# Order of the tensor engine's work in the last step of each head in stage_m: the last prompt query block's output product and the decode head-pick matmuls

A Trainium2 kernel in raw Bass, reviewed for correctness before it was run.

## The reference

~~~python
import math
import jax, jax.numpy as jnp
from jax import lax
import numpy as np
D_MODEL = 2048
BATCH = 1
SEQ = 512
DEPTH = 1
DEC_BATCH = 8
DEC_SEQ = 1
PAST_LEN = 2048
PAGE_SIZE = 128
ATTN_V_DIM = 128
ATTN_HEADS = (D_MODEL // 2) // ATTN_V_DIM
ATTN_QK_DIM = ATTN_V_DIM // 2
ATTN_WIDTH = ATTN_HEADS * ATTN_V_DIM
QK_WIDTH = ATTN_HEADS * 2 * ATTN_QK_DIM
SSM_WIDTH = D_MODEL - ATTN_WIDTH
SSM_CH = 16
SSM_GROUPS = SSM_WIDTH // SSM_CH
SSM_STATE = 64
MIX_WIDTH = ATTN_WIDTH + SSM_WIDTH
IN_WIDTH = 2 * QK_WIDTH + ATTN_WIDTH + SSM_WIDTH
DT_MIN = 1e-3
DT_MAX = 1e-1
PEER_HEADS = 8
PEER_TOPK = 16
PEER_NKEYS = 128
PEER_EXPERTS = PEER_NKEYS * PEER_NKEYS
PEER_QDIM = 256
PEER_HALF = PEER_QDIM // 2
PEER_BLOCK = 128
Q_BLOCK = 128
ROPE_THETA = 10000.0
EPS = 1e-6
NEG_INF = -1e30
kernel_name = 'hybrid_diffattn_s5_peer_decode_step'
def rmsnorm(x, g):
    xf = x.astype(jnp.float32)
    y = xf * lax.rsqrt(jnp.mean(xf * xf, axis=-1, keepdims=True) + EPS) * g.astype(jnp.float32)
    return y.astype(x.dtype)
def rope(x, pos):
    half = ATTN_QK_DIM // 2
    inv = 1.0 / (ROPE_THETA ** (jnp.arange(half, dtype=jnp.float32) * 2.0 / ATTN_QK_DIM))
    ang = pos.astype(jnp.float32)[:, None] * inv[None, :]
    c = jnp.cos(ang)[:, None, None, :]
    s = jnp.sin(ang)[:, None, None, :]
    xf = x.astype(jnp.float32)
    x1, x2 = xf[..., :half], xf[..., half:]
    return jnp.concatenate([x1 * c - x2 * s, x2 * c + x1 * s], axis=-1).astype(x.dtype)
def diff_attend(q, k, v, q_pos, k_pos, lam, g_sub, lam_init):
    b, tq = q.shape[0], q.shape[1]
    qb = min(Q_BLOCK, tq)
    nq = -(-tq // qb)
    pad = nq * qb - tq
    qp = jnp.pad(q, ((0, 0), (0, pad), (0, 0), (0, 0), (0, 0)))
    pp = jnp.pad(q_pos, (0, pad), mode='edge')
    q_blocks = qp.reshape(b, nq, qb, ATTN_HEADS, 2, ATTN_QK_DIM).swapaxes(0, 1)
    p_blocks = pp.reshape(nq, qb)
    kf = k.astype(jnp.float32)
    vf = v.astype(jnp.float32)
    scale = ATTN_QK_DIM ** -0.5
    def one_block(args):
        qi, pi = args
        s = jnp.einsum('bqhcd,bkhcd->bchqk', qi.astype(jnp.float32), kf) * scale
        mask = pi[:, None] >= k_pos[None, :]
        s = jnp.where(mask, s, NEG_INF)
        p = jax.nn.softmax(s, axis=-1)
        w = p[:, 0] - lam * p[:, 1]
        return jnp.einsum('bhqk,bkhd->bqhd', w, vf)
    o = lax.map(one_block, (q_blocks, p_blocks))
    o = o.swapaxes(0, 1).reshape(b, nq * qb, ATTN_HEADS, ATTN_V_DIM)[:, :tq]
    o = o * lax.rsqrt(jnp.mean(o * o, axis=-1, keepdims=True) + EPS)
    o = o * g_sub.astype(jnp.float32) * (1.0 - lam_init)
    return o.reshape(b, tq, ATTN_WIDTH)
def s5_scan(u, h0_re, h0_im, a_re, a_im, log_dt, b_re, b_im, c_re, c_im, d):
    uf = u.astype(jnp.float32)
    are = a_re.astype(jnp.float32)
    aim = a_im.astype(jnp.float32)
    dt = jnp.exp(log_dt.astype(jnp.float32))[:, None]
    mag = jnp.exp(are * dt)
    lr = mag * jnp.cos(aim * dt)
    li = mag * jnp.sin(aim * dt)
    den = are * are + aim * aim
    zr = lr - 1.0
    fr = (zr * are + li * aim) / den
    fi = (li * are - zr * aim) / den
    br = b_re.astype(jnp.float32)
    bi = b_im.astype(jnp.float32)
    bbar_re = fr[..., None] * br - fi[..., None] * bi
    bbar_im = fr[..., None] * bi + fi[..., None] * br
    bu_re = jnp.einsum('btgc,gpc->btgp', uf, bbar_re)
    bu_im = jnp.einsum('btgc,gpc->btgp', uf, bbar_im)
    al_re = jnp.broadcast_to(lr, bu_re.shape)
    al_im = jnp.broadcast_to(li, bu_im.shape)
    def combine(e1, e2):
        a1r, a1i, b1r, b1i = e1
        a2r, a2i, b2r, b2i = e2
        return (a1r * a2r - a1i * a2i,
                a1r * a2i + a1i * a2r,
                a2r * b1r - a2i * b1i + b2r,
                a2r * b1i + a2i * b1r + b2i)
    cum_r, cum_i, hr, hi = lax.associative_scan(combine, (al_re, al_im, bu_re, bu_im), axis=1)
    h0r = h0_re.astype(jnp.float32)[:, None]
    h0i = h0_im.astype(jnp.float32)[:, None]
    hr = hr + cum_r * h0r - cum_i * h0i
    hi = hi + cum_r * h0i + cum_i * h0r
    y = (jnp.einsum('btgp,gcp->btgc', hr, c_re.astype(jnp.float32))
         - jnp.einsum('btgp,gcp->btgc', hi, c_im.astype(jnp.float32))
         + d.astype(jnp.float32) * uf)
    b, t = u.shape[0], u.shape[1]
    return y.reshape(b, t, SSM_WIDTH), hr[:, -1], hi[:, -1]
def peer(h, w_q, sub_keys, u_tab, v_tab):
    n, dm = h.shape
    nb = -(-n // PEER_BLOCK)
    pad = nb * PEER_BLOCK - n
    hb_all = jnp.pad(h, ((0, pad), (0, 0))).reshape(nb, PEER_BLOCK, dm)
    keys = sub_keys.astype(jnp.float32)
    def block(hb):
        q = (hb @ w_q).astype(jnp.float32).reshape(PEER_BLOCK, PEER_HEADS, 2, PEER_HALF)
        s = jnp.einsum('thcd,hckd->thck', q, keys)
        s1, i1 = lax.top_k(s[:, :, 0], PEER_TOPK)
        s2, i2 = lax.top_k(s[:, :, 1], PEER_TOPK)
        ncand = PEER_TOPK * PEER_TOPK
        cand_s = (s1[..., :, None] + s2[..., None, :]).reshape(PEER_BLOCK, PEER_HEADS, ncand)
        cand_i = (i1[..., :, None] * PEER_NKEYS + i2[..., None, :]).reshape(PEER_BLOCK, PEER_HEADS, ncand)
        top_s, top_p = lax.top_k(cand_s, PEER_TOPK)
        idx = jnp.take_along_axis(cand_i, top_p, axis=-1)
        gate = jax.nn.softmax(top_s, axis=-1)
        u = u_tab[idx]
        act = jax.nn.gelu(jnp.einsum('thkd,td->thk', u, hb).astype(jnp.float32))
        v = v_tab[idx].astype(jnp.float32)
        return jnp.einsum('thk,thkd->td', gate * act, v).astype(h.dtype)
    return lax.map(block, hb_all).reshape(nb * PEER_BLOCK, dm)[:n]
def decoder_layer(x, pos, past_k, past_v, k_pos, h0_re, h0_im, lp, lam_init):
    b, t, _ = x.shape
    h = rmsnorm(x, lp['g_mix'])
    z = h @ lp['w_in']
    q, k, v, u = jnp.split(z, [QK_WIDTH, 2 * QK_WIDTH, 2 * QK_WIDTH + ATTN_WIDTH], axis=-1)
    q = rope(q.reshape(b, t, ATTN_HEADS, 2, ATTN_QK_DIM), pos)
    k = rope(k.reshape(b, t, ATTN_HEADS, 2, ATTN_QK_DIM), pos)
    v = v.reshape(b, t, ATTN_HEADS, ATTN_V_DIM)
    if past_k is None:
        k_all, v_all = k, v
    else:
        k_all = jnp.concatenate([past_k.astype(k.dtype), k], axis=1)
        v_all = jnp.concatenate([past_v.astype(v.dtype), v], axis=1)
    lam = (jnp.exp(jnp.sum(lp['lq1'].astype(jnp.float32) * lp['lk1'].astype(jnp.float32)))
           - jnp.exp(jnp.sum(lp['lq2'].astype(jnp.float32) * lp['lk2'].astype(jnp.float32)))
           + lam_init)
    attn = diff_attend(q, k_all, v_all, pos, k_pos, lam, lp['g_sub'], lam_init)
    y, hr, hi = s5_scan(u.reshape(b, t, SSM_GROUPS, SSM_CH), h0_re, h0_im,
                        lp['a_re'], lp['a_im'], lp['log_dt'], lp['b_re'], lp['b_im'],
                        lp['c_re'], lp['c_im'], lp['d'])
    y = jax.nn.gelu(y)
    y = y * jax.nn.sigmoid(y @ lp['w_glu'].astype(jnp.float32) + lp['b_glu'].astype(jnp.float32))
    mix = jnp.concatenate([attn.astype(x.dtype), y.astype(x.dtype)], axis=-1)
    x = x + mix @ lp['w_out']
    h2 = rmsnorm(x, lp['g_ffn'])
    x = x + peer(h2.reshape(b * t, D_MODEL), lp['pq'], lp['pk'], lp['pu'], lp['pv']).reshape(b, t, D_MODEL)
    k_rows = k.reshape(b, t, ATTN_HEADS, 2 * ATTN_QK_DIM)
    return x, k_rows, v, hr, hi
def setup_inputs(seed: int = 0) -> dict:
    key = jax.random.key(seed)
    ks = jax.random.split(key, 32)
    f32 = jnp.float32
    n_pages = PAST_LEN // PAGE_SIZE
    n_used = DEC_BATCH * n_pages
    n_pool = n_used + (n_used + 3) // 4
    nrm = lambda k, shape, s: jax.random.normal(k, shape, f32) * s
    page_table = jax.random.permutation(ks[0], n_pool)[:n_used].reshape(DEC_BATCH, n_pages).astype(jnp.int32)
    a_im_base = math.pi * jnp.arange(SSM_STATE, dtype=f32)
    return {
        'x_prompt': nrm(ks[1], (BATCH, SEQ, D_MODEL), 1.0),
        'x_sample': nrm(ks[2], (DEC_BATCH, DEC_SEQ, D_MODEL), 1.0),
        'cache_k': nrm(ks[3], (DEPTH, n_pool, PAGE_SIZE, ATTN_HEADS, 2 * ATTN_QK_DIM), 1.0),
        'cache_v': nrm(ks[4], (DEPTH, n_pool, PAGE_SIZE, ATTN_HEADS, ATTN_V_DIM), 1.0),
        'state_ssm_re': nrm(ks[5], (DEPTH, DEC_BATCH, SSM_GROUPS, SSM_STATE), 0.5),
        'state_ssm_im': nrm(ks[6], (DEPTH, DEC_BATCH, SSM_GROUPS, SSM_STATE), 0.5),
        'page_table': page_table,
        'g_mix': 1.0 + nrm(ks[7], (DEPTH, D_MODEL), 0.02),
        'w_in': nrm(ks[8], (DEPTH, D_MODEL, IN_WIDTH), D_MODEL ** -0.5),
        'lambda_q1': nrm(ks[9], (DEPTH, ATTN_QK_DIM), 0.1),
        'lambda_k1': nrm(ks[10], (DEPTH, ATTN_QK_DIM), 0.1),
        'lambda_q2': nrm(ks[11], (DEPTH, ATTN_QK_DIM), 0.1),
        'lambda_k2': nrm(ks[12], (DEPTH, ATTN_QK_DIM), 0.1),
        'g_sub': 1.0 + nrm(ks[13], (DEPTH, ATTN_V_DIM), 0.02),
        'ssm_a_re': -0.5 + nrm(ks[14], (DEPTH, SSM_GROUPS, SSM_STATE), 0.01),
        'ssm_a_im': a_im_base + nrm(ks[15], (DEPTH, SSM_GROUPS, SSM_STATE), 0.01),
        'ssm_log_dt': jax.random.uniform(ks[16], (DEPTH, SSM_GROUPS), f32, math.log(DT_MIN), math.log(DT_MAX)),
        'ssm_b_re': nrm(ks[17], (DEPTH, SSM_GROUPS, SSM_STATE, SSM_CH), (2 * SSM_CH) ** -0.5),
        'ssm_b_im': nrm(ks[18], (DEPTH, SSM_GROUPS, SSM_STATE, SSM_CH), (2 * SSM_CH) ** -0.5),
        'ssm_c_re': nrm(ks[19], (DEPTH, SSM_GROUPS, SSM_CH, SSM_STATE), (2 * SSM_STATE) ** -0.5),
        'ssm_c_im': nrm(ks[20], (DEPTH, SSM_GROUPS, SSM_CH, SSM_STATE), (2 * SSM_STATE) ** -0.5),
        'ssm_d': nrm(ks[21], (DEPTH, SSM_GROUPS, SSM_CH), 1.0),
        'w_glu': nrm(ks[22], (DEPTH, SSM_WIDTH, SSM_WIDTH), SSM_WIDTH ** -0.5),
        'b_glu': nrm(ks[23], (DEPTH, SSM_WIDTH), 0.01),
        'w_out': nrm(ks[24], (DEPTH, MIX_WIDTH, D_MODEL), MIX_WIDTH ** -0.5),
        'g_ffn': 1.0 + nrm(ks[25], (DEPTH, D_MODEL), 0.02),
        'peer_w_q': nrm(ks[26], (DEPTH, D_MODEL, PEER_HEADS * PEER_QDIM), D_MODEL ** -0.5),
        'peer_sub_keys': nrm(ks[27], (DEPTH, PEER_HEADS, 2, PEER_NKEYS, PEER_HALF), PEER_HALF ** -0.5),
        'peer_u': nrm(ks[28], (DEPTH, PEER_EXPERTS, D_MODEL), D_MODEL ** -0.5),
        'peer_v': nrm(ks[29], (DEPTH, PEER_EXPERTS, D_MODEL), PEER_HEADS ** -0.5),
        'g_final': 1.0 + nrm(ks[30], (D_MODEL,), 0.02),
    }
def reference(x_prompt, x_sample, cache_k, cache_v, state_ssm_re, state_ssm_im, page_table,
              g_mix, w_in, lambda_q1, lambda_k1, lambda_q2, lambda_k2, g_sub,
              ssm_a_re, ssm_a_im, ssm_log_dt, ssm_b_re, ssm_b_im, ssm_c_re, ssm_c_im, ssm_d,
              w_glu, b_glu, w_out, g_ffn, peer_w_q, peer_sub_keys, peer_u, peer_v, g_final):
    bp, tp = x_prompt.shape[0], x_prompt.shape[1]
    bs, ts = x_sample.shape[0], x_sample.shape[1]
    n_pages = page_table.shape[1]
    past_len = n_pages * PAGE_SIZE
    pos_p = jnp.arange(tp)
    pos_s = past_len + jnp.arange(ts)
    kpos_s = jnp.concatenate([jnp.arange(past_len), pos_s])
    h0_zero = jnp.zeros((bp, SSM_GROUPS, SSM_STATE), jnp.float32)
    xp, xs = x_prompt, x_sample
    kp_l, vp_l, rp_l, ip_l, ks_l, vs_l, rs_l, is_l = [], [], [], [], [], [], [], []
    for l in range(DEPTH):
        lam_init = 0.8 - 0.6 * math.exp(-0.3 * l)
        lp = {'g_mix': g_mix[l], 'w_in': w_in[l], 'lq1': lambda_q1[l], 'lk1': lambda_k1[l],
              'lq2': lambda_q2[l], 'lk2': lambda_k2[l], 'g_sub': g_sub[l],
              'a_re': ssm_a_re[l], 'a_im': ssm_a_im[l], 'log_dt': ssm_log_dt[l],
              'b_re': ssm_b_re[l], 'b_im': ssm_b_im[l], 'c_re': ssm_c_re[l], 'c_im': ssm_c_im[l],
              'd': ssm_d[l], 'w_glu': w_glu[l], 'b_glu': b_glu[l], 'w_out': w_out[l],
              'g_ffn': g_ffn[l], 'pq': peer_w_q[l], 'pk': peer_sub_keys[l],
              'pu': peer_u[l], 'pv': peer_v[l]}
        xp, kp, vp, rp, ip = decoder_layer(xp, pos_p, None, None, pos_p, h0_zero, h0_zero, lp, lam_init)
        pk = cache_k[l][page_table].reshape(bs, past_len, ATTN_HEADS, 2, ATTN_QK_DIM)
        pv = cache_v[l][page_table].reshape(bs, past_len, ATTN_HEADS, ATTN_V_DIM)
        xs, kn, vn, rn, inn = decoder_layer(xs, pos_s, pk, pv, kpos_s,
                                            state_ssm_re[l], state_ssm_im[l], lp, lam_init)
        kp_l.append(kp); vp_l.append(vp); rp_l.append(rp); ip_l.append(ip)
        ks_l.append(kn); vs_l.append(vn); rs_l.append(rn); is_l.append(inn)
    y_prompt = rmsnorm(xp, g_final)
    y_sample = rmsnorm(xs, g_final)
    return (y_prompt, y_sample,
            jnp.stack(kp_l), jnp.stack(vp_l), jnp.stack(rp_l), jnp.stack(ip_l),
            jnp.stack(ks_l), jnp.stack(vs_l), jnp.stack(rs_l), jnp.stack(is_l))
_drawn_inputs = setup_inputs
def setup_inputs(seed=0):
    import zlib
    import numpy as np
    out = dict(_drawn_inputs(seed))
    spreads = {}
    factors = {'lambda_q1': 3.535,
     'lambda_k1': 7.322,
     'g_sub': 3.034,
     'ssm_a_re': 15.479,
     'b_glu': 58.352,
     'g_final': 7.629,
     'lambda_k2': 4.169,
     'g_ffn': 4.123}
    for name, (base, spread) in spreads.items():
        noise = np.random.default_rng([zlib.crc32(name.encode()), seed]).standard_normal(out[name].shape)
        drawn = base * np.exp(spread * noise) if base else spread * noise
        out[name] = __import__('jax').numpy.asarray(drawn.astype(out[name].dtype))
    for name, factor in factors.items():
        out[name] = (out[name] * factor).astype(out[name].dtype)
    return out
~~~

## The kernel before

This version passed the check below.

Parts that the change does not touch are left out, as marked.

~~~python
from contextlib import ExitStack
import math
import numpy as np
import concourse.bass as bass
from concourse import mybir
F32 = mybir.dt.float32
F32R = mybir.dt.float32r
I32 = mybir.dt.int32
U32 = mybir.dt.uint32
ALU = mybir.AluOpType
ACT = mybir.ActivationFunctionType
AX = mybir.AxisListType
ds = bass.ds
P = 128
D = 2048
KT = D // P
NS, NT = 8, 512
T = NS + NT
HALVES = ((0, 264), (264, 256))
H = 8
PAST, PAGE = 2048, 128
NPG = PAST // PAGE
N_IN, N_GLU, N_OUT, N_PQ, N_EXP = 32, 4, 16, 16, 128
U_GLU = N_IN
U_OUT = U_GLU + N_GLU
U_PQ = U_OUT + N_OUT
U_EXP_U = U_PQ + N_PQ
U_EXP_V = U_EXP_U + N_EXP
N_UNITS = U_EXP_V + N_EXP
EPS = 1e-6
G = 64
GP = G // 2
CH, NST = 16, 64
CL = 8
NCH = NT // CL
# ... lines 36 to 49 left out
def common(nc, ctx, ins, outs):
# ... lines 51 to 65 left out
    m.sem = lambda n: ctx.enter_context(nc.semaphore(n))
# ... lines 67 to 76 left out
    m.acc = ctx.enter_context(nc.psum_tensor("acc", [P, 2, 2, 512], F32))
    m.aux = ctx.enter_context(nc.psum_tensor("aux", [P, 4, 512], F32))
# ... lines 79 to 91 left out
def split_lo(m, pool, u, s):
    pool.wait_ge(m.hi_done, u + 1)
    pool.tensor_tensor(m.wl[s][:, :, :], m.raw[s][:, :, :], m.wh[s][:, :, :].bitcast(F32), ALU.subtract).then_inc(m.lo_done, 1)
def unit_matmuls(m, pe, u, s, rhs_hi, rhs_lo, acc_slot, k_range=range(KT), first=True, wait_k=None, out=None):
    pe.wait_ge(m.lo_done, u + 3)
    pe.wait_ge(m.acc_free, u + 1)
# ... lines 98 to 115 left out
N_Q = N_U = N_K = N_V = 8
U_U, U_K, U_V = N_Q, N_Q + N_U, N_Q + N_U + N_K
CHP = 4
NCK = NS * NPG // CHP
RING = 3
# ... lines 121 to 124 left out
def stage_a(nc, m, ins, outs):
# ... lines 126 to 140 left out
    with nc.Block() as block:
# ... lines 142 to 261 left out
        def _(dve):
# ... lines 263 to 328 left out
            for t in range(U_U, U_K):
                plain(t, True)
            dve.wait_ge(lam_exps, 1)
            dve.tensor_tensor(m.lam[:, 4:5], m.lam[:, 3:4], m.lam[:, 2:3], ALU.subtract).then_inc(lam_done, 1)
# ... lines 333 to 338 left out
TAU_HI = 6.28125
TAU_MID = 0.0019350051879882812
TAU_LO = 2 * math.pi - TAU_HI - TAU_MID
MAGIC = 1.5 * 2.0 ** 23
QP = 4
PPQ = GP // QP
NC = NCH + NS
# ... lines 346 to 349 left out
VR = 6
HW = H * P // 2
PV_STEPS = ((0, 5), (5, 9), (9, 13), (13, 16))
E_MADE = {0: 0, 1: 1, 2: 2, 3: 3}
E_SLOT = {2: 0, 3: 1, 4: 2, 5: 3}
QQ_MADE = {7: (0, 0), 8: (0, 1), 9: (1, 0), 10: (1, 1), 22: (2, 0), 23: (2, 1), 25: (3, 0), 26: (3, 1)}
ROWS_SLOT = {10: 0, 14: 1, 26: 2, 33: 3}
SHIFT_SLOT = {12: 0, 16: 1, 28: 2, 35: 3}
FIX_SLOT = {18: (1, 2), 19: (3, 4)}
Y_SLOT = {21: 0, 24: 1, 31: 2, 38: 3}
TURN_SLOT = {22: 0, 25: 1, 32: 2, 39: 3}
GELU_SLOT = 41
GELU_HI = {42: 0, 43: 1}
GELU_LO = {43: 0, 44: 1, 45: 2, 46: 3}
GLU_SPLIT = {45: N_IN, 46: N_IN + 1}
RING_E = {q: 8 * q for q in range(QP)}
RING_ROWS = {0: 32, 1: 36, 2: 56, 3: 68}
RING_Y = {0: 40, 1: 48, 2: 60, 3: 72}
RING_TURN = {0: 44, 1: 52, 2: 64, 3: 76}
SB = 8
FIXED_HERE = 4
def stage_m(nc, m, ins, outs):
# ... lines 372 to 386 left out
    qt = at("qt", [P, PPQ, 9, CH])
    wtk = at("wtk", [P, NPG, NS * H]); wb = at("wb", [P, NPG, 32]); pvs = at("pvs", [P, HW])
    a1 = at("a1", [P, 2, GP]); a2 = at("a2", [P, 2, GP]); hn2 = at("hn2", [P, NS, 2, GP])
    st = at("stt", [P, 2, 2, 8]); vsel = at("vsel", [P, H])
    m.top = m.x0
    e = [at(f"e{j}", [P, 2, PPQ, CL, CH]) for j in range(2)]; et = at("et", [P, 2, PPQ, P]); tr2 = at("tr2", [P, PPQ, CL, CH]); tr = at("tr", [P, GP * CH])
# ... lines 393 to 408 left out
    S = {n: sem("m_" + n) for n in ("params_in bc_in state_in masks_in consts_in new_token_in ug_zero ug_in exps_ready exponents_ready sines_ready angles_ready powers_ready input_matrix_ready row_ready "
                                    "e_made steps_ready carried corrected lambda_exps lambda_sums new_products new_score max_ready softmax_exps columns_ready weights_done weights_kept new_weight chain_v chain_p "
                                    "ring_mm ring_kept states_done samples_done qq_done tz_zero shift_in first_added scored peaked exps turned turn_kept scaled weighed out_done out_kept "
                                    "page_used sums_kept picked pick_kept wb_ready state_out").split()}
    q_in = [sem(f"m_qin{j}") for j in range(2)]
    vp_in = [sem(f"m_vpin{j}") for j in range(VR)]
# ... lines 415 to 430 left out
    with nc.Block() as block:
        @block.sync
        def _(sp):
# ... lines 434 to 436 left out
            sp.dma_start(cm[:, :], ins["cmask"][:, :]).then_inc(S["masks_in"], 16)
            sp.dma_start(cmk[:, :], ins["causal"][:, :]).then_inc(S["consts_in"], 16)
            sp.dma_start(vsel[:, :], ins["vsel"][:, :]).then_inc(S["consts_in"], 16)
            sp.dma_start(vnew[:, :, :], m.vT[:, :, 0:NS].rearrange("h p b -> p h b")).then_inc(S["new_token_in"], 16)
            def load_page(i):
# ... lines 442 to 496 left out
        def _(act):
# ... lines 498 to 508 left out
            act.wait_ge(S["params_in"], 48)
            act.activation(f(3), f(2), ACT.Exp).then_inc(S["exps_ready"], 1)
            act.wait_ge(S["exponents_ready"], 1)
            act.activation(f(6), f(4), ACT.Exp).then_inc(S["exps_ready"], 1)
            act.wait_ge(S["angles_ready"], 1)
            act.activation(f(9), f(7), ACT.Sin).then_inc(S["sines_ready"], 1)
            act.activation(f(10), f(8), ACT.Sin).then_inc(S["sines_ready"], 1)
            for slot, (h, step) in enumerate(slots):
                s = h % 2
                if step == 0:
                    act.wait_ge(S["turned"], h + 1)
                    if h >= 2:
                        act.wait_ge(S["out_done"], 4 * (h - 1))
                    act.activation(vtok[:, s, :, :].rearrange("p a b -> p (a b)"), m.aux[:, 0, :], ACT.Copy).then_inc(S["turn_kept"], 1)
                if step < 4:
                    q, it = step, 4 * h + step
                    act.wait_ge(S["peaked"], it + 1)
                    if it >= 2:
                        act.wait_ge(S["weighed"], it - 1)
                    for c in range(2):
                        act.activation(ex[:, q % 2, c, 0:128 * (q + 1)], m.acc[:, 0, c, 0:128 * (q + 1)], ACT.Exp, bias=st[:, q % 2, c, 1:2], scale=0.125,
                                       accum_out=st[:, q % 2, c, 2:3]).then_inc(S["exps"], 1)
                if 1 <= step <= 4:
                    q, it = step - 1, 4 * h + step - 1
                    act.wait_ge(S["weighed"], it + 1)
                    if it >= 2:
                        act.wait_ge(S["out_done"], it - 1)
                    act.activation(wT[:, q % 2, 0:q + 1, :].rearrange("p a b -> p (a b)"), m.aux[:, 0, 0:128 * (q + 1)], ACT.Copy).then_inc(S["turn_kept"], 1)
                if step >= 2:
                    q, it = step - 2, 4 * h + step - 2
                    act.wait_ge(S["out_done"], it + 1)
                    act.activation(ot[:, h, NS + 128 * q:NS + 128 * q + 128], m.aux[:, 1, 0:128], ACT.Copy).then_inc(S["out_kept"], 1)
                if step == 4:
                    act.wait_ge(S["page_used"], NPG * (h + 1))
                    if h >= 1:
                        act.wait_ge(S["picked"], h)
                    act.activation(pvs[:, :], m.aux[:, 2, :], ACT.Copy).then_inc(S["sums_kept"], 1)
                if step == 5:
                    act.wait_ge(S["picked"], h + 1)
                    act.activation(ot[:, :, h], m.aux[:, 1, 256:256 + H], ACT.Copy).then_inc(S["pick_kept"], 1)
                if step == 5 and h + 2 < H:
                    act.wait_ge(S["out_done"], 4 * h + 4)
                    load_head(h + 2)
                if slot in E_SLOT:
                    q = E_SLOT[slot]
                    r = RING_E[q]
                    for n in range(4):
                        keep(r + n, et[:, n // 2, 4 * (n % 2):4 * (n % 2) + 4, :].rearrange("p a b -> p (a b)"), ring(r + n)).then_inc(S["ring_kept"], 1)
                    for n in range(4):
                        g0 = PPQ * q + 4 * (n % 2)
                        src = ring(r + 4 + n)[:, 0:4 * NC].rearrange("p (g n) -> p g n", g=4)
                        dst = hv[:, :, n // 2, g0:g0 + 4].rearrange("p n g -> p g n")
                        keep(r + 4 + n, vs[:, :, n // 2, g0:g0 + 4].rearrange("p n g -> p g n"), src[:, :, 0:NS])
                        act.activation(dst[:, :, 1:NCH], src[:, :, NS:NC - 1], ACT.Copy)
                        act.activation(dst[:, :, NC:NC + 1], src[:, :, NC - 1:NC], ACT.Copy).then_inc(S["ring_kept"], 1)
                if slot in ROWS_SLOT:
                    q = ROWS_SLOT[slot]
                    if q >= 1:
                        act.wait_ge(S["shift_in"], 16 * CL * q)
                    else:
                        act.wait_ge(S["ring_mm"], RING_E[QP - 1] + 8)
                    for n in range(4):
                        keep(RING_ROWS[q] + n, km[:, in_bank(n), :], ring(RING_ROWS[q] + n)[0:CH, :].rearrange("p (a b) -> p a b", b=P)).then_inc(S["ring_kept"], 1)
                if slot in SHIFT_SLOT:
                    q = SHIFT_SLOT[slot]
                    act.wait_ge(S["first_added"], q + 1)
                    act.wait_ge(S["tz_zero"], 2)
                    if q >= 2:
                        act.wait_ge(S["ring_mm"], RING_Y[q - 2] + 4)
                    for j in range(CL):
                        act.dma_start(tz[q % 2][CH * j:CH * j + CH, :, CH * (CL - 1 - j):P], km[:, :, 0:CH * (j + 1)]).then_inc(S["shift_in"], 16)
                if slot in Y_SLOT:
                    q = Y_SLOT[slot]
                    if q >= 1:
                        act.wait_ge(S["ring_mm"], RING_TURN[q - 1] + 4)
                    for n in range(4):
                        keep(RING_Y[q] + n, ys[:, n // 2, :, n % 2:n % 2 + 7:2, :].rearrange("p s a c -> p a s c"), ring(RING_Y[q] + n)[0:NC, :].rearrange("p (a s c) -> p a s c", a=4, s=CL)).then_inc(S["ring_kept"], 1)
                if slot in TURN_SLOT:
                    q = TURN_SLOT[slot]
                    for n in range(4):
                        tile, s0 = 2 * q + n // 2, 4 * (n % 2)
                        src = ring(RING_TURN[q] + n)[:, 0:4 * NC].rearrange("p (s n) -> p s n", s=4)
                        dst = yg[:, tile, NS:T].rearrange("p (n s) -> p s n", s=CL)
                        x = keep(RING_TURN[q] + n, dst[:, s0:s0 + 4, :], src[:, :, 0:NCH])
                        if s0 == 0:
                            x = act.activation(yg[:, tile, 0:NS], src[:, 0, NCH:NC], ACT.Copy)
                        x.then_inc(S["ring_kept"], 1)
                if slot == GELU_SLOT:
                    act.wait_ge(S["ring_kept"], RING_TURN[QP - 1] + 4)
                    for tile in range(8):
                        act.activation(yg[:, tile, :], yg[:, tile, :], ACT.Gelu_apprx_tanh).then_inc(m.gelu_ready, 1)
                if slot in GELU_HI:
                    for tile in range(4 * GELU_HI[slot], 4 * GELU_HI[slot] + 4):
                        act.wait_ge(m.gelu_ready, tile + 1)
                        act.activation(gh[:, tile, :], yg[:, tile, :], ACT.Copy).then_inc(m.gelu_hi, 1)
                if slot in GLU_SPLIT:
                    split_hi(m, act, GLU_SPLIT[slot], GLU_SPLIT[slot] % 2, U_GLU // 2)
        @block.tensor
        def _(pe):
            def use(r):
                if r >= 3:
                    pe.wait_ge(S["ring_kept"], r - 2)
                return ring(r)
            pe.wait_ge(S["new_products"], 1)
            pe.matmul(m.acc[:, 1, 0, 0:1], qk2[:, :, :, :].rearrange("p a b n -> p (a b n)"), m.ones[:, 0:1], start=True, stop=True).then_inc(S["new_score"], 1)
            for slot, (h, step) in enumerate(slots):
                s = h % 2
                if step == 0:
                    pe.wait_ge(q_in[s], 48 * (h // 2 + 1))
                if step < 4:
                    q, it = step, 4 * h + step
                    if it >= 1:
                        pe.wait_ge(S["exps"], 2 * it)
                    for c in range(2):
                        mm = pe.matmul(m.acc[:, 0, c, 0:128 * (q + 1)], qkv[64 * c:64 * c + 64, s, 0, 128 * q:128 * q + 128],
                                       qkv[64 * c:64 * c + 64, s, 1, 0:128 * (q + 1)], start=True, stop=True)
                    mm.then_inc(S["scored"], 1)
                if slot == 0:
                    pe.wait_ge(S["columns_ready"], 1)
                    pe.wait_ge(S["softmax_exps"], 2)
                    for j in range(NPG):
                        mm = pe.matmul(m.acc[:, 1, j // 8, 64 * (j % 8):64 * (j % 8) + 64], stT[:, P * j:P * j + P], mm_[:, :], start=True, stop=True)
                        if j % 8 == 7:
                            mm.then_inc(S["weights_done"], 1)
                    pe.matmul(m.aux[:, 3, 0:64], stT[:, PAST:PAST + 1].broadcast_to([P, P]), mm_[:, :], start=True, stop=True).then_inc(S["new_weight"], 1)
                if step == 0:
                    if h >= 1:
                        pe.wait_ge(S["turn_kept"], 5 * h)
                    for kb in range(4):
                        mm = pe.transpose(m.aux[:, 0, 128 * kb:128 * kb + 128], qkv[:, s, 2, 128 * kb:128 * kb + 128], m.ident[:, :])
                    mm.then_inc(S["turned"], 1)
                if 1 <= step <= 4:
                    q, it = step - 1, 4 * h + step - 1
                    pe.wait_ge(S["scaled"], it + 1)
                    pe.wait_ge(S["turn_kept"], 5 * h + 1 + q)
                    for kb in range(q + 1):
                        for c in range(2):
                            mm = pe.matmul(m.aux[:, 0, 128 * kb:128 * kb + 128], ex[:, q % 2, c, 128 * kb:128 * kb + 128], dg[:, q % 2, c, :],
                                           start=(c == 0), stop=(c == 1))
                    mm.then_inc(S["weighed"], 1)
                if step == 5:
                    pe.wait_ge(S["sums_kept"], h + 1)
                    pe.wait_ge(S["consts_in"], 32)
                    pe.wait_ge(S["out_kept"], 4 * h + 3)
                    for i in range(H // 2):
                        mm = pe.matmul(m.aux[:, 1, 256 + i:256 + H:4], pvs[:, P * i:P * i + P], vsel[:, i:H:4], start=True, stop=True, skip_group_check=True)
                    mm.then_inc(S["picked"], 1)
                if step >= 2:
                    q, it = step - 2, 4 * h + step - 2
                    if step == 2 and h >= 1:
                        pe.wait_ge(S["pick_kept"], h)
                    pe.wait_ge(S["turn_kept"], 5 * h + 2 + q)
                    if it >= 1:
                        pe.wait_ge(S["out_kept"], it)
                    for kb in range(q + 1):
                        mm = pe.matmul(m.aux[:, 1, 0:128], vtok[:, s, kb, :], wT[:, q % 2, kb, :], start=(kb == 0), stop=(kb == q))
                    mm.then_inc(S["out_done"], 1)
                if step < 4:
                    if step == 0:
                        pe.wait_ge(S["wb_ready"], h + 2)
                        if h >= 1:
                            pe.wait_ge(S["sums_kept"], h)
                    for j in range(*PV_STEPS[step]):
                        i = NPG * h + j
                        pe.wait_ge(vp_in[i % VR], 16 * (i // VR + 1))
                        for half in range(2):
                            c0 = 64 * half + 32 * (j % 2)
                            mm = pe.matmul(m.aux[c0:c0 + 32, 2, 0:HW], wb[:, j, :], vr[i % VR][:, HW * half:HW * half + HW], start=(j < 2), stop=(j >= NPG - 2))
                        mm.then_inc(S["page_used"], 1)
                if slot in E_SLOT:
                    q = E_SLOT[slot]
                    r = RING_E[q]
                    pe.wait_ge(S["weights_kept"], 3)
                    pe.wait_ge(S["e_made"], 2 * q + 2)
                    for n in range(4):
                        o = use(r + n)
                        for a in range(4):
                            mm = pe.transpose(o[:, P * a:P * a + P], e[q % 2][:, n // 2, 4 * (n % 2) + a, :, :].rearrange("p j c -> p (j c)"), m.ident[:, :])
                        mm.then_inc(S["ring_mm"], 1)
                    pe.wait_ge(S["ug_in"], 16 * CL)
                    for n in range(4):
                        o = use(r + 4 + n)
                        for a in range(4):
                            gp = PPQ * q + 4 * (n % 2) + a
                            for g2 in range(2):
                                mm = pe.matmul(o[64 * g2:64 * g2 + 64, NC * a:NC * a + NC], et[:, n // 2, 4 * (n % 2) + a, 64 * g2:64 * g2 + 64],
                                               ug[:, 2 * gp + g2, 0:NC], start=True, stop=True)
                        mm.then_inc(S["ring_mm"], 1)
                if slot in ROWS_SLOT:
                    q = ROWS_SLOT[slot]
                    pe.wait_ge(S["qq_done"], 2 * q + 2)
                    for n in (0, 2):
                        o = [use(RING_ROWS[q] + n + x) for x in range(2)]
                        for a in range(4):
                            for r in range(2):
                                for x in range(2):
                                    g = in_bank(n + x).start + 2 * a
                                    half = slice(NST * x, NST * x + NST)
                                    mm = pe.matmul(o[x][0:CH, P * a:P * a + P], bb[half, r, PPQ * q + g // 2, :], qq[half, q % 2, r, g // 2, 0:CL, :].rearrange("p j c -> p (j c)"),
                                                   start=(r == 0), stop=(r == 1))
                                    if a == 3 and r == 1:
                                        mm.then_inc(S["ring_mm"], 1)
                if slot in Y_SLOT:
                    q = Y_SLOT[slot]
                    pe.wait_ge(S["states_done"], 1)
                    pe.wait_ge(S["corrected"], FIXED_HERE)
                    pe.wait_ge(S["shift_in"], 16 * CL * (q + 1))
                    for n in (0, 2):
                        o = [use(RING_Y[q] + n + x) for x in range(2)]
                        for a in range(4):
                            for x in range(2):
                                pe.matmul(o[x][0:NC, P * a:P * a + P], ug[:, 16 * q + in_bank(n + x).start + 2 * a, NS:NC + NS], tz[q % 2][:, in_bank(n + x).start + 2 * a, :], start=True, stop=False)
                            for r in range(2):
                                for x in range(2):
                                    g = in_bank(n + x).start + 2 * a
                                    half = slice(NST * x, NST * x + NST)
                                    mm = pe.matmul(o[x][0:NC, P * a:P * a + P], hv[half, 0:NC, r, PPQ * q + g // 2], qq[half, q % 2, r, g // 2, 1:9, :].rearrange("p j c -> p (j c)"),
                                                   start=False, stop=(r == 1))
                                    if a == 3 and r == 1:
                                        mm.then_inc(S["ring_mm"], 1)
                if slot in TURN_SLOT:
                    q = TURN_SLOT[slot]
                    pe.wait_ge(S["ring_kept"], RING_Y[q] + 4)
                    for n in range(4):
                        o = use(RING_TURN[q] + n)
                        for a in range(4):
                            mm = pe.transpose(o[:, NC * a:NC * a + NC], ys[:, n // 2, 4 * (n % 2) + a, :, :].rearrange("p g c -> p (g c)"), m.ident[0:NC, 0:NC])
                        mm.then_inc(S["ring_mm"], 1)
        @block.vector
        def _(dve):
            ch = Chain(dve, S["chain_v"])
            tt = lambda o, a, b, op: ch(dve.tensor_tensor(o, a, b, op))
            ts = lambda o, a, s1, s2, o1, o2=None: ch(dve.tensor_scalar(o, a, s1, s2, o1, o2) if o2 is not None else dve.tensor_scalar(o, a, s1, None, o1))
            dve.memset(wb[:, :, :], 0.0).then_inc(S["wb_ready"], 1)
            ch(dve.tensor_tensor(tmp[:, :, :], m.qs[:, :, :], m.ks[:, :, :], ALU.mult))
            ch(dve.tensor_tensor(tmp[:, 0:4, :], tmp[:, 0:8:2, :], tmp[:, 1:8:2, :], ALU.add))
            dve.tensor_tensor(qk2[:, :, :, :], tmp[:, 0:4, :].unsqueeze(3).broadcast_to([P, 4, NS, 4]), m.hmask[:, :].unsqueeze(1).unsqueeze(1).broadcast_to([P, 4, NS, 4]), ALU.mult).then_inc(S["new_products"], 1)
            ch(dve.tensor_reduce(dsm[:, 3:4], m.aux[:, :, :].rearrange("p a n -> p (a n)"), AX.X, ALU.max))
            dve.wait_ge(S["new_score"], 1)
            ch(dve.tensor_tensor(dsm[:, 0:1], dsm[:, 3:4], m.acc[:, 1, 0, 0:1], ALU.max))
            dve.tensor_scalar(dsm[:, 1:2], dsm[:, 0:1], -0.125, None, ALU.mult).then_inc(S["max_ready"], 1)
            dve.wait_ge(S["masks_in"], 16 * 2)
            ch(dve.scalar_tensor_tensor(dsm[:, 4:5], cm[:, 1:2], lam[:, 4:5], cm[:, 0:1], ALU.mult, ALU.add))
            dve.wait_ge(S["softmax_exps"], 2)
            ch(dve.tensor_tensor(dsm[:, 2:3], dsm[:, 2:3], stT[:, PAST:PAST + 1], ALU.add))
            ch(dve.reciprocal(dsm[:, 5:6], dsm[:, 2:3]))
            ch(dve.tensor_tensor(dsm[:, 6:7], dsm[:, 5:6], dsm[:, 4:5], ALU.mult))
            dve.tensor_scalar(mm_[:, :], dm[:, :], dsm[:, 6:7], None, ALU.mult).then_inc(S["columns_ready"], 1)
            dve.wait_ge(S["params_in"], 48)
            dve.wait_ge(S["exps_ready"], 1)
            tt(f(5), f(1), f(3), ALU.mult)
            dve.tensor_tensor(f(4), f(0), f(3), ALU.mult).then_inc(S["exponents_ready"], 1)
            for out, quarter in ((7, 0.0), (8, 0.25)):
                ts(f(11), f(5), 1 / (2 * math.pi), quarter, ALU.mult, ALU.add)
                ts(f(11), f(11), MAGIC, None, ALU.add)
                ts(f(11), f(11), -MAGIC, None, ALU.add)
                ch(dve.scalar_tensor_tensor(f(12), f(11), -TAU_HI, f(5), ALU.mult, ALU.add))
                ch(dve.scalar_tensor_tensor(f(12), f(11), -TAU_MID, f(12), ALU.mult, ALU.add))
                ch(dve.scalar_tensor_tensor(f(12), f(11), -TAU_LO, f(12), ALU.mult, ALU.add))
                if quarter:
                    ts(f(12), f(12), math.pi / 2, None, ALU.add)
                ts(f(out), f(12), 3.1415925, -3.1415925, ALU.min, ALU.max)
            ch(dve.memset(pw[:, 0, 0, :], 1.0))
            dve.memset(pw[:, 1, 0, :], 0.0).then_inc(S["angles_ready"], 1)
            def powers(x, lo, n, by):
                a = [x[:, r, lo:lo + n, :] for r in range(2)]
                b = [x[:, r, by:by + 1, :].broadcast_to([P, n, GP]) for r in range(2)]
                t = s5sm[:, 13:13 + n, :]
                ch(cplx(dve, ch, x[:, 0, by + lo:by + lo + n, :], a[0], b[0], a[1], b[1], t, ALU.subtract))
                return cplx(dve, ch, x[:, 1, by + lo:by + lo + n, :], a[0], b[1], a[1], b[0], t, ALU.add)
            def all_powers():
                dve.wait_ge(S["angles_ready"], 1)
                dve.wait_ge(S["sines_ready"], 2)
                dve.wait_ge(S["exps_ready"], 2)
                tt(pw[:, 0, 1, :], f(6), f(10), ALU.mult)
                tt(pw[:, 1, 1, :], f(6), f(9), ALU.mult)
                ch(powers(pw, 1, 1, 1))
                ch(powers(pw, 1, 2, 2))
                powers(pw, 1, 4, 4).then_inc(S["powers_ready"], 1)
                dve.wait_ge(S["powers_ready"], 1)
            def input_matrix():
                tt(f(13), f(0), f(0), ALU.mult)
                tt(f(14), f(1), f(1), ALU.mult)
                tt(f(13), f(13), f(14), ALU.add)
                ch(dve.reciprocal(f(13), f(13)))
                ts(f(14), pw[:, 0, 1, :], -1.0, None, ALU.add)
                ch(cplx(dve, ch, f(15), f(14), f(0), pw[:, 1, 1, :], f(1), f(17), ALU.add))
                ch(cplx(dve, ch, f(16), pw[:, 1, 1, :], f(0), f(14), f(1), f(17), ALU.subtract))
                tt(f(15), f(15), f(13), ALU.mult)
                tt(f(16), f(16), f(13), ALU.mult)
                fr = [f(15 + r).unsqueeze(2).broadcast_to([P, GP, CH]) for r in range(2)]
                tb = tr[:, :].rearrange("p (g c) -> p g c", c=CH)
                dve.wait_ge(S["bc_in"], 32)
                ch(cplx(dve, ch, bb[:, 0, :, :], fr[0], bc[:, 0, :, :], fr[1], bc[:, 1, :, :], tb, ALU.subtract))
                cplx(dve, ch, bb[:, 1, :, :], fr[0], bc[:, 1, :, :], fr[1], bc[:, 0, :, :], tb, ALU.add).then_inc(S["input_matrix_ready"], 1)
                dve.wait_ge(S["input_matrix_ready"], 1)
            def step_matrices():
                for r in range(2):
# ... lines 807 to 816 left out
                ts(npw[:, :, :], pw[:, 1, :, :], -1.0, None, ALU.mult)
            dve.wait_ge(S["consts_in"], 32)
            for slot, (h, step) in enumerate(slots):
                if step < 4:
# ... lines 821 to 909 left out
RS = 5
GLU_TILES = ((0, 0), (0, 1), (1, 0), (1, 1))
HEADS_SCALED = ((0, 1), (2, 3, 4), (5, 6, 7), ())
HEADS_SPLIT = ((0,), (1, 2, 3), (4, 5, 6), (7,))
def stage_d(nc, m, ins, outs):
# ... lines 915 to 920 left out
    S = {n: sem("d_" + n) for n in "const_in x_in head_squared head_summed head_root root_inverse head_scaled gain_ready heads_hi heads_lo glu_tile glu_kept sigmoid_ready mixed mixed_hi mixed_lo squares_ready squares_summed residual_added".split()}
    with nc.Block() as block:
# ... lines 923 to 991 left out
        def _(pe):
            def head_sums(h):
# ... lines 994 to 996 left out
                for hf, (c0, n) in enumerate(HALVES):
                    mm = pe.matmul(m.aux[:, 2 * (h % 2) + hf, 0:n], m.ones[:, :], sq[:, h % 4, c0:c0 + n], start=True, stop=True)
                mm.then_inc(S["head_summed"], 1)
            pe.wait_ge(m.gelu_lo, 8)
# ... lines 1001 to 1027 left out
            def add_squares(s, count, first=False, last=False):
                pe.wait_ge(S["squares_ready"], count)
                for h, (c0, n) in enumerate(HALVES):
                    mm = pe.matmul(m.aux[:, h, 0:n], m.ones[:, :], sq[:, s, c0:c0 + n], start=first, stop=last, skip_group_check=True)
                mm.then_inc(S["squares_summed"], 1)
            unit_matmuls(m, pe, U_OUT + 1, 1, m.hh, m.hl, 1)
            add_squares(0, 1, first=True)
            with pe.Fori(0, N_OUT // 2 - 1) as i:
                for s in range(2):
                    unit_matmuls(m, pe, i * 2 + (U_OUT + s + 2), s, m.hh, m.hl, s)
                    add_squares(1 - s, i * 2 + (s + 2))
            add_squares(1, KT, last=True)
        @block.vector
        def _(dve):
# ... lines 1042 to 1074 left out
TK = 16
HK = H * TK
NA = P
ND = T - NA
DT, DW = 4, ND // 4
ROWS = (NA,) + (DW,) * DT
BW = 28
NB = ND // BW
BB = BW // 4
NEG = -3.0e38
GRP, NG = 4, 32
GW = 4
# ... lines 1087 to 1090 left out
def stage_e(nc, m, ins, outs):
# ... lines 1092 to 1112 left out
    S = {n: sem("e_" + n) for n in "keys_in iota_in root_ready h_ready h_hi h_lo tok_turned tok_kept query_ready scored scores_kept head_taken chain idx_ready h_placed iota_placed best_shifted exps_ready choice_ready choice_turned keys_ready spread_done side_kept dotted dots_gelu st0 st1 gates_stored".split()}
# ... lines 1114 to 1118 left out
    with nc.Block() as block:
# ... lines 1120 to 1227 left out
        def _(pe):
# ... lines 1229 to 1242 left out
            def scores(i, first=False):
                for s in range(2):
# ... lines 1245 to 1247 left out
                    key = keysT[:, ds(i * 2 + s, 1), :].rearrange("p a n -> p (a n)")
                    pe.matmul(m.aux[:, 2 * s + 1, 0:P], stg[:, s, 0:NA], key, start=True, stop=True)
                    for t in range(DT):
                        mm = pe.matmul(m.aux[0:DW, 2 * s, P * t:P * t + P], stg[:, s, NA + DW * t:NA + DW * t + DW], key, start=True, stop=True)
                    mm.then_inc(S["scored"], 1)
            def dense(e, s):
# ... lines 1254 to 1269 left out
            def spread(n, b, side):
                pe.wait_ge(S["keys_ready"], b + 1)
                pe.wait_ge(S["side_kept"], side)
                for t in range(4):
                    r = 4 * (n % 2) + t
                    mm = pe.matmul(m.acc[:, 0, 1, P * t:P * t + P], keyrow[:, r, 0:P], keyrow[:, 8 + r, 0:P], start=True, stop=True)
                mm.then_inc(S["spread_done"], 1)
            first_query()
# ... lines 1278 to 1280 left out
            unit_matmuls(m, pe, U_PQ + 2, 0, m.hh, m.hl, 0)
            scores(0, True)
            unit_matmuls(m, pe, U_PQ + 3, 1, m.hh, m.hl, 1)
            with pe.Fori(0, H - 2) as i:
# ... lines 1285 to 1452 left out
def stage_f(nc, m, ins, outs):
# ... lines 1454 to 1465 left out
    S = {n: sem("g_" + n) for n in "x_in ain0 ain1 gin0 gin1 weighed first_weighed weighed_hi first_hi weighed_lo first_lo sum_added tile_done rows_added y_kept y_turned squares_ready squares_summed root_ready out_ready out_stored".split()}
    ain, gin = [S["ain0"], S["ain1"]], [S["gin0"], S["gin1"]]
    vg_in = [sem(f"g_vgin{j}") for j in range(GW)]
    with nc.Block() as block:
# ... lines 1470 to 1483 left out
        def _(sp):
# ... lines 1485 to 1487 left out
            with sp.Fori(0, NG // 2 - 1) as i:
                turn_loads(sp, i, False)
            turn_loads(sp, NG // 2 - 1, True)
            for k in range(KT):
                sp.wait_ge(S["out_ready"], k + 1)
# ... lines 1493 to 1506 left out
        def _(act):
# ... lines 1508 to 1537 left out
            with act.Fori(0, NG // 2 - 1) as i:
                turn(i, False)
            turn(NG // 2 - 1, True)
            for k in range(KT - 4, KT):
                square(k)
# ... lines 1543 to 1546 left out
        def _(pe):
            def add_squares(k):
                pe.wait_ge(S["squares_ready"], k + 1)
                for h, (c0, n) in enumerate(HALVES):
                    mm = pe.matmul(m.aux[:, h, 0:n], m.ones[:, :], sq[:, k % 4, c0:c0 + n], start=(k == 0), stop=(k == KT - 1), skip_group_check=True)
                mm.then_inc(S["squares_summed"], 1)
            def turn(i, last):
# ... lines 1554 to 1578 left out
            with pe.Fori(0, NG // 2 - 1) as i:
                turn(i, False)
            turn(NG // 2 - 1, True)
            for k in range(KT - 4, KT):
                add_squares(k)
# ... lines 1584 to 1642 left out
def program(nc, ins, outs):
    with ExitStack() as ctx:
        m = common(nc, ctx, ins, outs)
        dram = lambda n, s: nc.dram_tensor(n, s, F32).ap()
# ... lines 1647 to 1652 left out
        for stage in (stage_a, stage_m, stage_d, stage_e, stage_f):
            own = []
            def new(name):
                own.append(nc.alloc_semaphore(name))
# ... lines 1657 to 1669 left out
def _constants():
    c = {"ident": np.eye(P), "ones": np.ones((P, P)), "eps": np.full((P, 1), EPS), "iota": np.tile(np.arange(P), (P, 1))}
# ... lines 1672 to 1676 left out
    ang = (pos[None, :] * np.tile(inv, 4)[:, None]).astype(f)
    c["cos_t"], c["sin_t"] = np.cos(ang), np.sin(ang)
    c["dmask"] = ((r // 4 % 8) * H + 2 * (r // 32) + r // 2 % 2)[:, None] == np.arange(64)
    c["cmask"] = r[:, None] % 2 == np.arange(2)
    c["vsel"] = (r[:, None] % 32 == np.arange(H)) & (r[:, None] // 64 == np.arange(H) // 4)
    c["causal"] = np.where(np.arange(P)[:, None] >= np.arange(P)[None, :], 0, -1e30)
    return {n: np.ascontiguousarray(a, dtype=f) for n, a in c.items()}
_OUTS = {"k_t": (8, P, T), "v_t": (8, P, T), "ssm_prompt": (P, 2, GP), "ssm_sample": (P, NS, 2, GP), "y_t": (P, KT, T)}
def kernel(x_prompt, x_sample, cache_k, cache_v, state_ssm_re, state_ssm_im, page_table,
# ... lines 1686 to 1714 left out
    ins = {n: nc.dram_tensor(n, a.shape, mybir.dt.from_np(a.dtype), kind="ExternalInput").ap() for n, a in arrays.items()}
    outs = {n: nc.dram_tensor(n, s, F32, kind="ExternalOutput").ap() for n, s in _OUTS.items()}
# ... lines 1717 to 1726 left out
~~~

## The change

In step 5 of each head the tensor engine has two pieces of attention work: the output product of the last query block, and the small matmuls with `vsel` that pick the decode sample's attention sums out of `pvs`. The change issues the output product first, so that it no longer queues behind the wait for the copy of the page sums into `pvs`. The scalar engine already takes the output before the pick, so the producer order now matches the consumer order. The matmuls, their operands and their semaphores stay as they were.

~~~diff
--- before.py
+++ after.py
@@ -645,15 +645,8 @@
                         for c in range(2):
                             mm = pe.matmul(m.aux[:, 0, 128 * kb:128 * kb + 128], ex[:, q % 2, c, 128 * kb:128 * kb + 128], dg[:, q % 2, c, :],
                                            start=(c == 0), stop=(c == 1))
                     mm.then_inc(S["weighed"], 1)
-                if step == 5:
-                    pe.wait_ge(S["sums_kept"], h + 1)
-                    pe.wait_ge(S["consts_in"], 32)
-                    pe.wait_ge(S["out_kept"], 4 * h + 3)
-                    for i in range(H // 2):
-                        mm = pe.matmul(m.aux[:, 1, 256 + i:256 + H:4], pvs[:, P * i:P * i + P], vsel[:, i:H:4], start=True, stop=True, skip_group_check=True)
-                    mm.then_inc(S["picked"], 1)
                 if step >= 2:
                     q, it = step - 2, 4 * h + step - 2
                     if step == 2 and h >= 1:
                         pe.wait_ge(S["pick_kept"], h)
@@ -662,8 +655,15 @@
                         pe.wait_ge(S["out_kept"], it)
                     for kb in range(q + 1):
                         mm = pe.matmul(m.aux[:, 1, 0:128], vtok[:, s, kb, :], wT[:, q % 2, kb, :], start=(kb == 0), stop=(kb == q))
                     mm.then_inc(S["out_done"], 1)
+                if step == 5:
+                    pe.wait_ge(S["sums_kept"], h + 1)
+                    pe.wait_ge(S["consts_in"], 32)
+                    pe.wait_ge(S["out_kept"], 4 * h + 3)
+                    for i in range(H // 2):
+                        mm = pe.matmul(m.aux[:, 1, 256 + i:256 + H:4], pvs[:, P * i:P * i + P], vsel[:, i:H:4], start=True, stop=True, skip_group_check=True)
+                    mm.then_inc(S["picked"], 1)
                 if step < 4:
                     if step == 0:
                         pe.wait_ge(S["wb_ready"], h + 2)
                         if h >= 1:
~~~

## The check

The check is the build for the chip, then a run in the instruction-level simulator with its race detector on. The run must end, and the outputs must be finite and agree with the reference within bounds. The ways it can end:

A. it passes
B. a data race: two accesses to the same memory (SBUF, PSUM or DRAM) that nothing orders, a PSUM bank conflict among them
C. a semaphore race: a wait that different increments can meet, or an increment or clear that is not ordered with a wait and can change what the wait sees
D. deadlock or hang: instructions wait on each other for ever, whether the build finds the cycle, the simulator stops, or the run times out
E. NaN or inf turns up in an output or on the way
F. wrong values: finite, but they differ from the reference by more than the check allows
G. a read of memory that was never written or still holds another tile's data, or an access out of bounds
H. the build refuses the kernel: no space, an operand or instruction that the hardware rules do not allow, or a check of the builder such as low-precision accumulation
I. the chip stops the program with an error

## The review, before the run

The change moves one block of PE code. Nothing is added or removed, so increments per head are unchanged: one `picked`, four `out_done`, four `out_kept`, one `pick_kept`. What matters is which PE and ACT accesses the new order leaves unordered.

**Deadlock.** In step 5 the output product waits for `turn_kept` >= 5h+5 and, through `it` = 4h+3, `out_kept` >= 4h+3. ACT gives both in step 4. The pick then waits for `sums_kept` >= h+1, also from ACT step 4, which needs `page_used` from PE step 3 and `picked` >= h from the previous head. ACT step 5 waits for `out_done` >= 4h+4 and then `picked` >= h+1, the order in which PE now produces them. There is no cycle.

**`pvs`, `vtok`, `wT`.** `pvs` is written by ACT before `sums_kept` h+1. It is rewritten only after `picked` h+1. `wT` and `vtok` keep their `turn_kept` and `out_done` guards. These are safe.

**Accumulation bits.** The output group closes with `stop=(kb == q)` before the pick's `start=True` clears the bank's bits. Clearing bits leaves the data alone, and no later matmul adds to columns 0:128. The old order had the same property the other way round. Values are unaffected.

**PSUM bank `aux[:, 1]`.** It has two tenants: the output product in columns 0:128 and the pick in columns 256:264. Both cover all 128 partitions. PE writes both and ACT reads both. The Trainium skill's PSUM page states that two engines on one bank and quadrant collide even at disjoint columns, so the bank needs ordering as a whole.

In the old order, the pick waited for `out_kept` >= 4h+3, the read of block `it` = 4h+2, the latest output then in the bank. The block 4h+3 product followed in PE order. After `out_done` 4h+4, PE did not touch the bank until step 2 of head h+1, behind `pe.wait_ge(S["pick_kept"], h)`. Both ACT reads of step 5 fell in that quiet interval.

In the new order for h = 0:
- PE waits for `out_kept` >= 3, writes columns 0:128 and raises `out_done` to 4.
- PE waits for `sums_kept` >= 1, `consts_in` >= 32 and `out_kept` >= 3. The last was already met a few lines earlier by `pe.wait_ge(S["out_kept"], it)`, so it orders nothing new.
- PE issues four matmuls into `m.aux[:, 1, 256 + i:256 + H:4]`.
- ACT passes `act.wait_ge(S["out_done"], it + 1)` at 4, reads `m.aux[:, 1, 0:128]` and only then raises `out_kept` to 4.

Nothing puts PE's pick write after that ACT read. `sums_kept` cannot do it, because ACT raises it in step 4 before it reaches the step 5 read. Nor does the read wait for the pick: `picked` is awaited only after it.

The overlap is likely in time too. ACT finishes the 512-column copy into `pvs`, raises `sums_kept`, and goes on to the read, whose `out_done` is probably already there. The same `sums_kept` releases the pick. Every head repeats this. The wait needed is `4 * h + 4`; the index did not follow the move.

The one doubt is whether the detector works by bank or by byte, since the columns are disjoint. The choice of `out_kept` in the pick and the `pick_kept` guard at step 2 make sense only under a bank rule, and the earlier code kept to that rule.

**Other banks.** `aux[:, 0]`, `aux[:, 2]`, `acc[:, 0]` and the ring keep their code and guards. Shapes, dtypes and constants are untouched, so no new build refusal is expected.

The place that deserves the least trust is `pe.wait_ge(S["out_kept"], 4 * h + 3)` in its new position.

Chances: A 8%, B 86%, C 1%, D 1%, E 0.5%, F 1.5%, G 0.5%, H 0.5%, I 1%.

Forecast: B

## The result

The version failed with a data race.

~~~text
PsumBankConflict: PSUM bank conflict (core 0): Activation READ(aux) and the earlier PE WRITE(aux) both use PSUM bank 5, partitions 0-31, and nothing orders them: the earlier instruction is PE instruction #3600 and engine Activation is only synchronized with PE instructions through #3596. Two engines may not access one 2048-byte PSUM bank within the same 32-partition quadrant at the same time, reads included and whether or not their bytes overlap (here partitions 0-127 on PE and 0-127 on Activation): the bank is one single-ported RAM per partition and the hardware does not arbitrate. On trn2 the NEFF runs to completion and NRT reports TRAINIUM_NC_ERROR_TYPE_PSUM_COLLISION (NRT_EXEC_COMPLETED_WITH_ERR, code 1004), a colliding read can return corrupted data and a colliding Activation or DVE write is mostly dropped; measured for every pairing of a PE write, an Activation read or write and a DVE read or write in one block, clean across quadrants and across banks. Order the two with a semaphore wait, or put them on different banks. (neuron-cc's scheduler fences such pairs, in a pass concourse does not run; Tile serializes the accesses to each PSUM bank.)
Prior Instruction I-9449 :  PE Matmult out=[dt.float32@aux_set+771:[[2048, 128], [4, 2]]] in=[dt.float32@vsel_6294_set+3:[[8, 128], [4, 2]], dt.float32@pvs_6289_set+384:[[512, 128], [1, 128]]] start_tensor_calc=True stop_tensor_calc=True tile_size=(128, 128) tile_position=(0, 0)  update:S[m_picked]++1
Current Instruction I-8594 : ACT Activation wait:S[m_out_done]>=4 out=[dt.float32@ot_6271_set+392:[[4160, 128], [1, 128]]] in=[dt.float32@aux_set+512:[[2048, 128], [1, 128]], 0, 1, 0] func=ActivationFunctionType.Copy  update:S[m_out_kept]++1
~~~

## Why

**The fault.** In step 5 of each head, bank `aux[:, 1]` holds two results. The output product of the last query block is in columns 0:128, and the pick is in columns 256:264. The tensor engine writes both and the scalar engine reads both.

After the move, the tensor engine issues the output product, raises `out_done`, and then runs the pick behind these waits:

- `pe.wait_ge(S["sums_kept"], h + 1)`
- `pe.wait_ge(S["consts_in"], 32)`
- `pe.wait_ge(S["out_kept"], 4 * h + 3)`

None of them covers the scalar engine's read of that output product. `sums_kept` is raised in step 4, before the scalar engine reaches that read. `out_kept` at 4h+3 covers the previous block's read, and the output product has already waited for that value through `pe.wait_ge(S["out_kept"], it)` with `it` = 4h+3. The read of block 4h+3 raises `out_kept` only to 4h+4.

In the other direction, the read waits only for `act.wait_ge(S["out_done"], it + 1)`. The scalar engine does not wait for `picked` >= h+1 until after the read. So pick write and output read are unordered.

**The message, counted out.**

- The reader waits for `S[m_out_done]>=4` and writes `ot_6271_set+392`. Since 392 = NS + 128·3, this is h = 0, q = 3.
- It reads `aux_set+512`, which is `aux[:, 1]` from column 0.
- The writer's output is `aux_set+771` = 512 + 256 + 3, its `vsel` offset is 3 and its `pvs` offset is 384 = 128·3. This is the pick matmul for i = 3, the one that raises `picked`.
- If `acc` fills banks 0 to 3, `aux[:, 1]` is bank 5, as reported.
- The writer is PE instruction #3600, and Activation is synchronized only through #3596. The gap of four fits the four pick matmuls following the last matmul of the output product.

**Why the old order passed.** The pick came first, behind `out_kept` >= 4h+3, which then covered the latest output read of the bank. The output product followed in tensor-engine order. Waiting for `out_done` >= 4h+4 therefore also put the scalar engine after the pick. The wait's value was right for that position, not for the new one.

**Repair.** None is shown. The smallest, not run, is to raise the wait in the moved block:

~~~python
pe.wait_ge(S["out_kept"], 4 * h + 4)
~~~

The pick then starts only after the read of block 4h+3. This is a real ordering of the two accesses, not a way to quiet the checker. The printed code shows no cycle: that read needs `out_done` 4h+4, which now precedes the pick in tensor-engine order, and the scalar engine waits for `picked` h+1 only afterwards. The tensor engine does then stall for that read, so the move may gain little. Restoring the old order also works, and that version passed the check.

**What is not settled.** The report stops at head 0, so the same race in later heads follows from the code, not from a run. The construction of `slots` is left out, though both printed loops walk the same list, and the argument takes a head's steps to come in order in it, step 4 before step 5. No run shows that the repaired version passes or how fast it is.

## On a chip

It can do harm on a chip whenever the pick matmuls and the scalar engine's read overlap in time: the Trainium skill's PSUM page reports that such a pair on one bank and quadrant raises a collision error (status 1004), even at disjoint columns, and that colliding readers mostly get wrong data, less of it for smaller footprints. The tool message names the same error and says that a colliding read can return corrupted data. How often these short accesses would overlap on hardware is not shown.

## The review in hindsight

The review was right, and it found the exact pair the tool reported. The deciding step was to ask what the old wait still ordered in its new place: "The last was already met a few lines earlier by `pe.wait_ge(S["out_kept"], it)`, so it orders nothing new." It then checked the opposite direction, noting that `picked` is awaited only after the read, and so ruled out order by either path.

Its open doubt, whether the detector works by bank or by byte, is closed by the message: "whether or not their bytes overlap". The remark that overlap is "likely in time" was not needed, since the detector asked only whether anything orders the two, and no run shows how the two would fall in time on hardware.

## What to carry to other kernels

When a block of instructions moves past another on the same engine, recompute every wait value it carries: a count that named the latest read of a shared bank before the move may name the one before it afterwards. A `wait_ge` that repeats the semaphore and value of an earlier wait on the same engine, with nothing that lowers the semaphore between them, orders nothing new. Treat a PSUM bank as one resource per 32-partition quadrant: results in disjoint columns of it still need ordering between accesses by two engines, a read against a read included.
